# Four-layer transformer trunk with differential, gated-recurrent and sliding-window attention

A Trainium2 kernel in Tile, and a series of changes to it. Each change is traced through the code, then its result is given.

`run` walks four layers; each runs one attention method, `diff_attention`, `hgrn2` or `swa`, and then `ffn`. Dense projections are Python generators on `self.queue`: `fill` and `fill_to` step them between attention pieces, so TensorE has matmuls to run while VectorE and ScalarE do softmax and norms. For the projections, weights and activations are split into high and low F32R parts that are multiplied separately and summed in PSUM and, after `colmm`, by `join`. The PSUM pool has two tags, `mm` and `acc`, with four one-bank slots each; the attention projections use `mm`, while scores and `pv` outputs use `acc`. The scheduler derives waits from tile accesses, and a tile takes its slot at its first write, once an earlier holder's accesses have finished.

## The inputs

The reference program's inputs, by name, type and shape:

~~~text
x: float32 [1, 256, 1024]
p: float32 [4, 1, 256, 256]
rel_bias: float32 [32, 16]
hg_lower_bound: float32 [4, 1024]
da_w_in: float32 [2, 1024, 3072]
da_lambda: float32 [2, 4, 64]
da_subln: float32 [2, 128]
da_w_out: float32 [2, 1024, 1024]
hg_w_in: float32 [1, 1024, 4096]
hg_gnorm: float32 [1, 128]
hg_w_out: float32 [1, 1024, 1024]
sw_w_in: float32 [1, 1024, 1280]
sw_sinks: float32 [1, 16]
sw_w_out: float32 [1, 1024, 1024]
ln_g: float32 [4, 2, 1024]
ln_b: float32 [4, 2, 1024]
w_up: float32 [4, 1024, 4096]
w_down: float32 [4, 4096, 1024]
w_ple: float32 [4, 256, 1024]
w_ple_gate: float32 [4, 1024, 1024]
~~~

## The kernel

This version passes the check below. Parts that the changes do not touch are left out, as marked.

~~~python
import math
import numpy as np
import concourse.bass as bass
from concourse import mybir
from concourse.masks import make_identity
F32 = mybir.dt.float32
F32R = mybir.dt.float32r
BF16 = mybir.dt.bfloat16
U8 = mybir.dt.uint8
AF = mybir.ActivationFunctionType
ALU = mybir.AluOpType
PSUM = bass.MemoryType.PSUM
DRAM = bass.MemoryType.DRAM
P = 128
D = 1024
S = 256
KT = D // P
DEPTH = 4
ALPHA = (2 * DEPTH) ** 0.25
LN_EPS = 1e-5
RMS_EPS = 1e-6
NEG = -1.0e30
UL = 384
LEVELS = [1, 2, 4, 8, 16, 32, 64]
CH = 2048
HC = 1024
WBUF = 8
RBUF = 3
LS, LV, RV = 3, 2, 1
TAIL = 3
WARM = 10
NA = (2, 2, 3, 2)
def backward(ap):
    dims = [list(d) for d in ap.ap]
    step, n = dims[-1]
    dims[-1] = [-step, n]
    return bass.AP(ap.tensor, ap.offset + (n - 1) * step, dims)
class Weights:
    def __init__(self, tiles):
        self.tiles = tiles
    def sl(self, o, n):
        h, r = o // HC, o % HC
        return [t[h][:, r : r + n] for t in self.tiles]
class Tokens(list):
    def __init__(self, both):
        super().__init__([both[:, :, 0, :], both[:, :, 1, :]])
        self.both = both
class Trunk:
    def __init__(self, tc, ctx, ins, out):
# ... lines 50 to 59 left out
        self.cp = ec(tc.tile_pool(name="cp", bufs=1))
        self.wp = ec(tc.tile_pool(name="wp", bufs=1))
        self.hp = ec(tc.tile_pool(name="hp", bufs=1))
        self.sp = ec(tc.tile_pool(name="sp", bufs=4))
        self.ps = ec(tc.tile_pool(name="ps", bufs=4, space=PSUM))
        self.dr = ec(tc.tile_pool(name="dr", bufs=1, space=DRAM))
    def nm(self, s):
        self.n += 1
        return f"{s}_{self.n}"
    def mm_ps(self):
        return self.ps.tile([P, 512], F32, name=self.nm("mm"), tag="mm")
    def acc_ps(self):
        return self.ps.tile([P, 512], F32, name=self.nm("acc"), tag="acc")
    def push(self, gen):
        self.queue.append(gen)
        return gen
    def fill(self, us):
        while us > 0.05 and self.queue:
            try:
                us -= next(self.queue[0])
            except StopIteration:
                self.queue.pop(0)
    def fill_to(self, gen):
        while any(g is gen for g in self.queue):
            try:
                next(self.queue[0])
            except StopIteration:
                self.queue.pop(0)
    def fill_all(self):
        while self.queue:
            self.fill_to(self.queue[0])
    def split(self, hi, lo, src):
        return (
            self.nc.scalar.activation(hi, src, AF.Copy),
            self.nc.vector.tensor_tensor(lo, src, hi.bitcast(F32), op=ALU.subtract),
        )
    def mark(self, engine, r, lag):
        self.marks[engine].append((self.wpos + lag, r.ins.name))
    def behind(self, r, engine):
        for n, name in reversed(self.marks[engine]):
            if self.wpos > n:
                self.tc.add_manual_dep(
                    r.ins, name,
                    mybir.DependencyInfo(
                        mybir.DependencyClass.NoSync, mybir.DependencyReason.DATA
                    ),
                    reason="order",
                )
                break
    def raw(self, shape):
        return self.wp.tile(shape, F32, name=self.nm("wr"), tag="wr", bufs=RBUF)
    def preload(self, pieces=1):
        self.ahead.append(self.read_w(pieces))
    def load_w(self, pieces=1):
        return self.ahead.pop(0) if self.ahead else self.read_w(pieces)
    def read_w(self, pieces):
# ... lines 116 to 123 left out
        for o in range(0, CH, HC):
            for t, tag in zip(tiles, ("wh", "wl")):
                t.append(self.wp.tile([P, HC], F32R, name=self.nm(tag), tag=tag, bufs=WBUF))
            step = min(self.step, CH // pieces)
            for r in range(0, HC, step):
# ... lines 129 to 133 left out
                self.behind(b, "v")
        return Weights(tiles)
    def mm3(self, out, l, r, start, stop):
        mm = self.nc.tensor.matmul
        mm(out, l[0], r[0], start=start, stop=False)
        mm(out, l[0], r[1], start=False, stop=False)
        mm(out, l[1], r[0], start=False, stop=stop)
    def tokmm(self, out, hT, kts, blk, w, offs, start, stop, n=512):
        sl = slice(blk * P, blk * P + P)
        for i, kt in enumerate(kts):
            self.mm3(
                out, [x[:, kt, sl] for x in hT], w.sl(offs[i], n),
                start and i == 0, stop and i == len(kts) - 1,
            )
            yield 0.65 * n / 512
    def colmm(self, bank, hT, w, col, width):
        mm = self.nc.tensor.matmul
        ws = [w.sl(kt * width + col, P) for kt in range(KT)]
        for kt, (wh, _) in enumerate(ws):
            mm(bank, wh, hT.both[:, kt].rearrange("p a t -> p (a t)"), start=kt == 0, stop=False)
            yield 0.23
        for kt, (_, wl) in enumerate(ws):
            mm(bank[:, S:], wl, hT[0][:, kt, :], start=False, stop=kt == KT - 1)
            yield 0.12
    def join(self, out, bank, rev=False):
        x = self.wp.tile([P, S], F32, name=self.nm("cr"), tag="cr", bufs=2)
        self.nc.scalar.copy(x, bank[:, S:])
        views = [y.rearrange("p (b t) -> p b t", b=2) for y in (out, bank[:, :S], x)]
        if rev:
            views[1:] = [backward(y) for y in views[1:]]
        self.nc.vector.tensor_tensor(*views, op=ALU.add)
    def col2(self, hT, done):
        w = self.load_w()
        for c in range(2):
            ps = self.mm_ps()
            yield from self.colmm(ps, hT, w, c * P, 256)
            done(c, ps)
    def half(self, hT, evac, first=False):
        ws, ps = {}, {}
        order = [(0, 0), (0, 1), (1, 0), (1, 1)]
        if first:
            order = [(c, blk) for blk, c in order]
        for blk, c in order:
            if c not in ws:
                ws[c] = self.load_w(4 if first else 1)
            if c == 0:
                ps[blk] = self.mm_ps()
# ... lines 181 to 186 left out
    def part(self, hT, w, c, blk, pieces):
        for ps, (o, n) in pieces:
            yield from self.tokmm(
                ps, hT, (2 * c, 2 * c + 1), blk, w, (o, 1024 + o), c == 0, c == 3, n=n
            )
    def new_hT(self):
        t = self.hp.tile([P, KT, 2, S], F32R, name=self.nm("hT"), tag="hT", bufs=2)
        return Tokens(t)
    def load_x(self, blk, k, pool):
        xr = pool.tile([P, 4, P], F32, name=self.nm("qk"), tag="qk", bufs=4)
        self.nc.sync.dma_start(xr, self.ins["xT"][blk][:, k : k + 4])
        sl = slice(blk * P, blk * P + P)
        self.split(self.hT[0][:, k : k + 4, sl], self.hT[1][:, k : k + 4, sl], xr)
    def setup(self):
        nc, cp = self.nc, self.cp
        self.hT = self.new_hT()
        z = self.wp.tile([P, 512], BF16, name="z", tag="cr", bufs=2)
        nc.vector.memset(z, 0.0)
        pz = self.acc_ps()
        for _ in range(WARM):
            nc.tensor.matmul(pz, z[:, :P], z, start=True, stop=True)
        self.ident = cp.tile([P, P], F32, name="ident")
        make_identity(nc, self.ident)
        self.mhalf = cp.tile([P, 4], F32, name="mhalf")
        nc.gpsimd.memset(self.mhalf, -0.5)
    def bias_rows(self, pool):
        nc, cp, ins = self.nc, self.cp, self.ins
        rb = cp.tile([32, 16], F32, name="rb")
        oh = pool.tile([32, UL], F32, name=self.nm("aT"), tag="aT", bufs=6)
        nc.sync.dma_start(rb, ins["rel_bias"])
        nc.sync.dma_start(oh, ins["onehot"])
        mk = pool.tile([16, 2, UL], F32, name=self.nm("e"), tag="e", bufs=2)
        nc.sync.dma_start(mk, ins["bmask"].rearrange("a i -> (a i)").partition_broadcast(16))
        pu = self.acc_ps()
        nc.tensor.matmul(pu[:16, :UL], rb, oh, start=True, stop=True)
        self.ud = []
        for a in range(2):
            u = pool.tile([16, UL], F32, name=self.nm("aT"), tag="aT", bufs=6)
# ... lines 225 to 227 left out
            d = self.dr.tile([16, UL], F32, name=f"ud{a}")
            nc.sync.dma_start(d, u)
            self.ud.append(d)
    def setup3(self):
        self.h = [self.hp.tile([P, D], F32, name=f"h{b}") for b in range(2)]
        for b in range(2):
            self.nc.sync.dma_start(self.h[b], self.ins["x"][b * P : b * P + P, :])
    def bias_tile(self, pool):
        return pool.tile([P, 16, 256], F32, name=self.nm("bt"), tag="bt", bufs=1)
    def load_bias(self, bt, a, lo, hi):
        d = self.ud[a]
        src = bass.AP(d.tensor, d.offset + lo * UL, [[1, P], [UL, hi - lo], [1, 256]])
        self.nc.sync.dma_start(bt[:, lo:hi], src)
    def load_ln(self, i, j):
        g = self.hp.tile([P, D], F32, name=self.nm("lng"), tag="lng", bufs=1)
        b = self.hp.tile([P, D], F32, name=self.nm("lnb"), tag="lnb", bufs=1)
        self.nc.sync.dma_start(g, self.ins["ln_g"][i, j].partition_broadcast(P))
        self.nc.sync.dma_start(b, self.ins["ln_b"][i, j].partition_broadcast(P))
        return g, b
    def rpow(self, out, var, scale, eps):
        nc = self.nc
        n = var.shape[-1]
        t = self.sp.tile([P, n], F32, name=self.nm("rp"), tag=f"rp{n}")
        nc.vector.tensor_scalar(t, var, scale, eps, op0=ALU.mult, op1=ALU.add)
        nc.gpsimd.tensor_tensor(out, t, self.mhalf[:, :n], op=ALU.pow)
    def to_hT(self, src, blk, hT):
        nc = self.nc
        sl = slice(blk * P, blk * P + P)
        for hf in range(2):
            pt = self.mm_ps()
            for j in range(4):
                c = (hf * 4 + j) * P
                nc.tensor.transpose(pt[:, j * P : j * P + P], src[:, c : c + P], self.ident)
            ks = slice(hf * 4, hf * 4 + 4)
            pv = pt.rearrange("p (k t) -> p k t", k=4)
            self.split(hT[0][:, ks, sl], hT[1][:, ks, sl], pv)
    def layer_norm(self, blk, acc, gb):
        nc = self.nc
        h = self.h[blk]
        st = self.sp.tile([P, 2, 6], F32, name=self.nm("bs"), tag="bs")
# ... lines 268 to 271 left out
        mv = self.sp.tile([P, 2], F32, name=self.nm("mv"), tag="mv")
        nc.vector.bn_aggr(mv, st)
        rs = self.sp.tile([P, 1], F32, name=self.nm("rs"), tag="rs")
        self.rpow(rs, mv[:, 1:2], 1.0, LN_EPS)
        for hf in range(2):
            s = slice(hf * 512, hf * 512 + 512)
            nc.vector.scalar_tensor_tensor(
                h[:, s], h[:, s], mv[:, 0:1], gb[0][:, s], op0=ALU.subtract, op1=ALU.mult
            )
        for hf in range(2):
            s = slice(hf * 512, hf * 512 + 512)
            nc.vector.scalar_tensor_tensor(
                h[:, s], h[:, s], rs, gb[1][:, s], op0=ALU.mult, op1=ALU.add
            )
    def scores(self, qs, ks):
        ps = [[self.acc_ps() for _ in range(2)] for _ in range(2)]
        sc = [
            [[ps[b][m][:, i * (P + P * b) : (i + 1) * (P + P * b)] for b in range(2)]
             for m in range(2)]
            for i in range(2)
        ]
        for b in range(2):
            for i in range(2):
                for m in range(2):
                    r = slice(64 * m, 64 * m + 64)
                    self.nc.tensor.matmul(
                        sc[i][m][b], qs[i][r, b * P : b * P + P], ks[i][r, 0 : b * P + P],
                        start=True, stop=True,
                    )
        return sc
    def out_begin(self, oT):
        self.wo, self.po, self.oT = [], {}, oT
    def out_part(self, c, blk):
        def gen():
            if c == 0:
                self.po[blk] = [self.mm_ps() for _ in range(2)]
            if blk == 0:
                self.wo.append(self.load_w())
            yield from self.part(
                self.oT, self.wo[c], c, blk, list(zip(self.po[blk], ((0, 512), (512, 512))))
            )
        return self.push(gen())
    def out_end(self, i, later):
        self.fill_all()
        gb = self.load_ln(i, 0)
        hT = self.new_hT()
        self.layer_norm(0, self.po[0], gb)
        for c in later:
            self.out_part(c, 1)
        def norm1():
            self.layer_norm(1, self.po[1], gb)
            yield 0.0
        self.push(norm1())
        if self.pp is None:
            for p in self.ple(i):
                self.push(p)
        self.fill(5.9)
        self.to_hT(self.h[0], 0, hT)
        self.fill_all()
        self.hT = hT
    def ple(self, i):
# ... lines 333 to 335 left out
        def gen(blk):
            if blk == 0:
                pr = self.raw([P, 2, S])
                nc.sync.dma_start(pr, self.ins["pT"][i])
                for t in ("prh", "prl"):
                    ph.append(
                        self.wp.tile([P, 2, S], F32R, name=self.nm(t), tag=t, bufs=1)
# ... lines 343 to 345 left out
            pp = self.hp.tile([P, D], F32, name=self.nm("pp"), tag=f"pp{blk}")
            pps.append(pp)
            for hf in range(2):
                ps = self.mm_ps()
                yield from self.tokmm(
                    ps, ph, (0, 1), blk, w[0], (hf * 512, 1024 + hf * 512), True, True
                )
                nc.scalar.copy(pp[:, hf * 512 : hf * 512 + 512], ps)
        return [gen(0), gen(1)]
    def ffn(self, i, last):
        nc, tc = self.nc, self.tc
        hT = self.hT
        NJ = 16
        with tc.tile_pool(name=f"fp{i}", bufs=4) as fp:
            pad = fp.tile([P, 96], F32, name=self.nm("pad"), tag="pad", bufs=1)
            nc.gpsimd.memset(pad[:, :1], 0.0)
            us = {}
            def new_u(j):
                us[j] = [
                    fp.tile([P, 2, S], F32R, name=self.nm(t), tag=t, bufs=TAIL + 2)
                    for t in ("uh", "ul")
                ]
            def relu2(ps, n):
                r = fp.tile([P, 512], F32, name=self.nm("r"), tag="r", bufs=2)[:, :n]
                x = nc.scalar.activation(r, ps, AF.Relu)
                x = nc.vector.tensor_tensor(r, r, r, op=ALU.mult)
                self.mark("v", x, RV)
                return r
            wa = {}
            def up_tok(js, blk):
# ... lines 376 to 388 left out
                def fin():
                    for i, j in enumerate(js):
                        pt = self.mm_ps()
                        for c in range(2):
                            o = (2 * i + c) * P
                            nc.tensor.transpose(
                                pt[:, c * P : c * P + P], r[:, o : o + P], self.ident
                            )
                        sl = slice(blk * P, blk * P + P)
                        pv = pt[:, :256].rearrange("p (k t) -> p k t", k=2)
                        self.split(us[j][0][:, :, sl], us[j][1][:, :, sl], pv)
                fins.append(fin)
            def up(j):
                r = fp.tile([P, 512], F32, name=self.nm("r"), tag="r", bufs=2)
                def done(c, ps):
                    self.join(r[:, c * S : c * S + S], ps)
                yield from self.col2(hT, done)
                nc.vector.scalar_tensor_tensor(r, r, 0.0, r, op0=ALU.max, op1=ALU.mult)
                new_u(j)
                self.split(us[j][0], us[j][1], r.rearrange("p (k t) -> p k t", k=2))
# ... lines 409 to 424 left out
            def down(j, w, blk, hf):
                yield from self.tokmm(
                    acc[blk][hf], us[j], (0, 1), blk, w,
                    (hf * 512, 1024 + hf * 512), j == 0, j == NJ - 1,
                )
# ... lines 430 to 466 left out
            for blk in range(2):
# ... lines 468 to 471 left out
                pieces = list(zip(ps, cols))
                for group in (pieces,) if blk == 0 else [[x] for x in pieces]:
                    for c in range(4):
                        self.push(self.part(h2, wg[c], c, blk, group))
                if blk == 0:
                    self.fill(8.13)
                    self.to_hT(self.h[1], 1, h2)
                if blk == 1 and not last:
                    self.fill(4.05)
                    self.to_hT(self.h[0], 0, h3)
                self.fill_all()
                h, pp = self.h[blk], self.pp[blk]
                for acc1, (o, n) in pieces:
                    s = slice(o, o + n)
                    sg = fp.tile([P, 512], F32, name=self.nm("sg"), tag="sg", bufs=2)[:, :n]
                    nc.scalar.activation(sg, acc1, AF.Sigmoid)
                    nc.vector.tensor_tensor(sg, sg, pp[:, s], op=ALU.mult)
                    nc.vector.tensor_tensor(h[:, s], h[:, s], sg, op=ALU.add)
                    if last:
                        nc.sync.dma_start(self.out[blk * P : blk * P + P, s], h[:, s])
            self.hT = h3
            self.pp = None
    def finish_hT(self):
        self.fill(3.25)
        self.to_hT(self.h[1], 1, self.hT)
    def diff_attention(self, i):
        nc, tc, ins = self.nc, self.tc, self.ins
        j = i // 3
        lam_init = 0.8 - 0.6 * math.exp(-0.3 * i)
        spans = (slice(0, P), slice(P, 384))
        bspans = (slice(P, S), slice(0, S))
        with tc.tile_pool(name=f"ap{i}", bufs=2) as ap:
            hT = self.hT
            v = ap.tile([P, 2, D], F32, name=self.nm("v"), tag="v", bufs=1)
            def vhalf(hf, first=False):
                def evac(blk, ps):
                    nc.scalar.copy(v[:, blk, hf * 512 : hf * 512 + 512], ps)
                return self.push(self.half(hT, evac, first))
            v0 = vhalf(0, i == 0)
            if i > 0:
                self.finish_hT()
                bt = self.bias_tile(ap)
                self.load_bias(bt, 0, 0, 16)
            else:
                self.load_x(0, 0, ap)
                self.fill(2.6)
# ... lines 518 to 524 left out
            lamt = ap.tile([P, 4, 64], F32, name=self.nm("lam"), tag="lam", bufs=1)
# ... lines 526 to 528 left out
            sub = ap.tile([P, P], F32, name=self.nm("sub"), tag="sub", bufs=1)
            nc.sync.dma_start(sub, ins["da_subln"][j].partition_broadcast(P))
            ls = ap.tile([P, 2], F32, name=self.nm("ls"), tag="ls", bufs=1)
            lj = ap.tile([P, 64], F32, name=self.nm("lj"), tag="lj", bufs=1)
# ... lines 533 to 538 left out
            nlam = ap.tile([P, 1], F32, name=self.nm("nlam"), tag="nlam", bufs=1)
            nc.vector.tensor_tensor(nlam, ls[:, 1:2], ls[:, 0:1], op=ALU.subtract)
            nc.vector.tensor_scalar(nlam, nlam, -lam_init, None, op0=ALU.add)
            oT = self.new_hT()
            qks, es, aTs, recs, pos, osb = {}, {}, {}, {}, {}, {}
            def qk_gen(hd):
                def done(c, ps):
                    if c == 0:
                        qks[hd] = ap.tile([P, 2, S], F32, name=self.nm("qk"), tag="qk", bufs=4)
                    self.join(qks[hd][:, c, :], ps, c == 0)
                return self.push(self.col2(hT, done))
            def soft2(hd):
                qk = [qks.pop(hd), qks.pop(hd + 1)]
                sc = self.scores([x[:, 0] for x in qk], [x[:, 1] for x in qk])
                for i in range(2):
                    soft(hd + i, sc[i])
            def soft(hd, sc):
                e = ap.tile([P, 2, 384], F32, name=self.nm("e"), tag="e", bufs=2)
                mx = self.sp.tile([P, 2, 2], F32, name=self.nm("mx"), tag="mx")
                sm = self.sp.tile([P, 2, 2], F32, name=self.nm("sm"), tag="sm")
                for b, s in enumerate(spans):
                    for m in range(2):
                        nc.vector.tensor_tensor_reduce(
                            out=e[:, m, s], in0=sc[m][b], in1=bt[:, 2 * hd + m, bspans[b]],
                            op0=ALU.add, op1=ALU.max, scale=1.0, scalar=-3.0e38,
                            accum_out=mx[:, b, m : m + 1],
                        )
                self.mark('v', nc.vector.tensor_scalar(mx, mx, -0.125, None, op0=ALU.mult), LV)
                for m in range(2):
                    for b, s in enumerate(spans):
                        x = nc.scalar.activation(
                            e[:, m, s], e[:, m, s], AF.Exp, bias=mx[:, b, m : m + 1],
                            scale=0.125, accum_out=sm[:, b, m : m + 1],
                        )
                self.mark("s", x, LS)
                rec = self.sp.tile([P, 2, 2], F32, name=self.nm("rec"), tag="rec", bufs=8)
                nc.vector.reciprocal(rec, sm)
                cf = self.sp.tile([P, 2], F32, name=self.nm("cf"), tag="cf")
                nc.vector.scalar_tensor_tensor(
                    cf, rec[:, :, 1], nlam, sm[:, :, 0], op0=ALU.mult, op1=ALU.mult
                )
                for b, s in enumerate(spans):
                    nc.vector.scalar_tensor_tensor(
                        e[:, 0, s], e[:, 1, s], cf[:, b : b + 1], e[:, 0, s],
                        op0=ALU.mult, op1=ALU.add,
                    )
                es[hd], recs[hd] = e, rec
            def attT(hd):
                e = es.pop(hd)
                pt = self.mm_ps()
                for n in range(3):
                    s = slice(n * P, n * P + P)
                    nc.tensor.transpose(pt[:, s], e[:, 0, s], self.ident)
                aT = ap.tile([P, 384], F32, name=self.nm("aT"), tag="aT", bufs=6)
                nc.scalar.copy(aT, pt[:, :384])
                aTs[hd] = aT
            def pv(hd):
                aT, rec = aTs.pop(hd), recs.pop(hd)
                c = slice(hd * P, hd * P + P)
                po = self.acc_ps()
                mm = nc.tensor.matmul
                mm(po[:, 0:P], aT[:, 0:P], v[:, 0, c], start=True, stop=True)
                mm(po[:, P:S], aT[:, P:S], v[:, 0, c], start=True, stop=False)
                mm(po[:, P:S], aT[:, S:384], v[:, 1, c], start=False, stop=True)
                sq = self.sp.tile([P, 2], F32, name=self.nm("sq"), tag="sq")
                o = ap.tile([P, S], F32, name=self.nm("o"), tag="o", bufs=2)
                for b in range(2):
                    s = slice(b * P, b * P + P)
                    nc.scalar.activation(
                        o[:, s], po[:, s], AF.Square, scale=rec[:, b, 0:1],
                        accum_out=sq[:, b : b + 1],
                    )
                rs = self.sp.tile([P, 2], F32, name=self.nm("rs2"), tag="rs2")
                self.rpow(rs, sq, 1.0 / P, RMS_EPS)
                nc.vector.scalar_tensor_tensor(
                    rs, rs, 1.0 - lam_init, rec[:, :, 0], op0=ALU.mult, op1=ALU.mult
                )
                for b in range(2):
                    s = slice(b * P, b * P + P)
                    nc.vector.scalar_tensor_tensor(
                        o[:, s], po[:, s], rs[:, b : b + 1], sub, op0=ALU.mult, op1=ALU.mult
                    )
                osb[hd], pos[hd] = o, po
            def outT(hd):
                o, pt = osb.pop(hd), pos.pop(hd)
                for b in range(2):
                    s = slice(b * P, b * P + P)
                    nc.tensor.transpose(pt[:, S + b * P : S + b * P + P], o[:, s], self.ident)
                self.split(
                    *(x[:, hd, :].rearrange("p (b t) -> p b t", b=2) for x in oT),
                    backward(pt[:, S:].rearrange("p (b t) -> p b t", b=2)),
                )
            gens = [qk_gen(hd) for hd in range(8)]
            v1 = vhalf(1)
            self.fill_to(v0)
            if i == 0:
                bt = self.bias_tile(ap)
                self.load_bias(bt, 0, 0, 4)
            for hd in range(0, 8, 2):
                self.fill_to(gens[hd + 1])
                self.fill(2.93)
                if i == 0 and hd == 0:
                    self.load_bias(bt, 0, 4, 8)
                if i == 0 and hd == 2:
                    self.load_bias(bt, 0, 8, 16)
                    self.setup3()
                last = (hd - 2, hd - 1) if hd > 0 else ()
                for n in last:
                    attT(n)
                soft2(hd)
                self.fill(2.6)
                if 0 < hd <= 4:
                    pv(hd - 2)
                    self.fill(1.3)
                    pv(hd - 1)
                    self.fill(2.6)
                    for n in last:
                        outT(n)
            self.fill_to(v1)
            for n in (6, 7):
                attT(n)
            self.out_begin(oT)
            for c, blk in ((0, 0), (1, 0), (0, 1), (1, 1)):
                self.out_part(c, blk)
            pv(4)
            self.fill(1.3)
            pv(5)
            self.fill(1.3)
            pv(6)
            outT(4)
            self.fill(1.95)
            pv(7)
            outT(5)
            self.fill(1.63)
            outT(6)
            self.fill(1.3)
            outT(7)
            self.fill_all()
            self.out_part(2, 0)
            self.out_part(3, 0)
            self.out_end(i, (2, 3))
    def swa(self, i):
        nc, tc, ins = self.nc, self.tc, self.ins
        spans = (slice(0, P), slice(P, 384))
        bspans = (slice(P, S), slice(0, S))
        with tc.tile_pool(name=f"ap{i}", bufs=2) as ap:
            hT = self.hT
            for p in self.ple(i):
                self.push(p)
            self.finish_hT()
            oT = self.new_hT()
            kv = ap.tile([P, 2, S], F32, name=self.nm("kv"), tag="kv", bufs=1)
            v = ap.tile([P, 2, P], F32, name=self.nm("v"), tag="v", bufs=1)
            def kv_done(c, ps):
                self.join(kv[:, c, :], ps)
            kvg = self.push(self.col2(hT, kv_done))
            bt = self.bias_tile(ap)
            self.load_bias(bt, 1, 0, 16)
            sk = ap.tile([P, 16], F32, name=self.nm("sk"), tag="sk", bufs=1)
            nc.sync.dma_start(sk, ins["sw_sinks"][0].partition_broadcast(P))
            sk8 = ap.tile([P, 16], F32, name=self.nm("sk8"), tag="sk8", bufs=1)
            nc.vector.tensor_scalar(sk8, sk, 8.0, None, op0=ALU.mult)
            qs, es, aTs = {}, {}, {}
            def q_gen(c):
                def done(n, ps):
                    q = ap.tile([P, S], F32, name=self.nm("q"), tag="q", bufs=6)
                    self.join(q, ps, True)
                    qs[2 * c + n] = q
                return self.push(self.col2(hT, done))
            def soft2(a):
                sc = self.scores([qs.pop(a), qs.pop(a + 1)], [kv[:, 0]] * 2)
                for i in range(2):
                    soft(a + i, sc[i])
            def soft(a, sc):
                e = ap.tile([P, 2, 384], F32, name=self.nm("e"), tag="e", bufs=4)
                mx = self.sp.tile([P, 2, 2], F32, name=self.nm("mx"), tag="mx")
                sm = self.sp.tile([P, 2, 2], F32, name=self.nm("sm"), tag="sm")
                for b in range(2):
                    for g in range(2):
                        nc.vector.tensor_tensor_reduce(
                            out=e[:, g, spans[b]], in0=sc[g][b],
                            in1=bt[:, 8 * g + a, bspans[b]],
                            op0=ALU.add, op1=ALU.max, scale=1.0, scalar=-3.0e38,
                            accum_out=mx[:, b, g : g + 1],
                        )
                skb = [
                    t[:, a::8].unsqueeze(1).to_broadcast([P, 2, 2]) for t in (sk8, sk)
                ]
                nc.vector.tensor_tensor(mx, mx, skb[0], op=ALU.max)
                self.mark('v', nc.vector.tensor_scalar(mx, mx, -0.125, None, op0=ALU.mult), LV)
                se = self.sp.tile([P, 2, 2], F32, name=self.nm("se"), tag="se")
                nc.vector.tensor_tensor(se, mx, skb[1], op=ALU.add)
                for g in range(2):
                    for b, s in enumerate(spans):
                        nc.scalar.activation(
                            e[:, g, s], e[:, g, s], AF.Exp, bias=mx[:, b, g : g + 1],
                            scale=0.125, accum_out=sm[:, b, g : g + 1],
                        )
                self.mark("s", nc.scalar.activation(se, se, AF.Exp), LS)
                nc.vector.tensor_tensor(sm, sm, se, op=ALU.add)
                nc.vector.reciprocal(sm, sm)
                for g in range(2):
                    for b, s in enumerate(spans):
                        nc.vector.tensor_scalar(
                            e[:, g, s], e[:, g, s], sm[:, b, g : g + 1], None, op0=ALU.mult
                        )
                es[a] = e
            def attT(a):
                e = es.pop(a)
                aTs[a] = []
                for g in range(2):
                    pt = self.acc_ps()
                    for n in range(3):
                        s = slice(n * P, n * P + P)
                        nc.tensor.transpose(pt[:, s], e[:, g, s], self.ident)
                    t = ap.tile([P, 384], F32, name=self.nm("aT"), tag=f"aT{g}", bufs=3)
                    nc.scalar.copy(t, pt[:, :384])
                    aTs[a].append(t)
            def pv(a):
                aT = aTs.pop(a)
                po = self.acc_ps()
                mm = nc.tensor.matmul
                for g in range(2):
                    r = slice(64 * g, 64 * g + 64)
                    mm(po[r, 0:P], v[:, 0, r], aT[g][:, 0:P], start=True, stop=True)
                    mm(po[r, P:S], v[:, 0, r], aT[g][:, P:S], start=True, stop=False)
                    mm(po[r, P:S], v[:, 1, r], aT[g][:, S:384], start=False, stop=True)
                self.split(
                    *(x[:, a, :].rearrange("p (b t) -> p b t", b=2) for x in oT),
                    backward(po[:, :S].rearrange("p (b t) -> p b t", b=2)),
                )
            gens = [q_gen(c) for c in range(4)]
            self.fill_to(kvg)
            self.fill(2.6)
            pt = self.acc_ps()
            for b in range(2):
                s = slice(b * P, b * P + P)
                nc.tensor.transpose(pt[:, s], kv[:, 1, s], self.ident)
            nc.scalar.copy(v.rearrange("p a t -> p (a t)"), pt[:, :S])
            def pv2(a):
                pv(a)
                pv(a + 1)
            def attT2(a):
                attT(a)
                attT(a + 1)
            for a in range(0, 8, 2):
                self.fill_to(gens[a // 2])
                self.fill(1.3)
                if a > 2:
                    pv2(a - 4)
                if a == 6:
                    self.out_begin(oT)
                    for c, blk in ((0, 0), (1, 0), (0, 1)):
                        self.out_part(c, blk)
                soft2(a)
                self.fill(3.25)
                if a > 0:
                    attT2(a - 2)
            self.fill(1.3)
            pv2(4)
            self.fill(1.95)
            attT2(6)
            self.out_part(2, 0)
            self.fill(2.6)
            pv2(6)
            self.fill_all()
            self.out_part(3, 0)
            self.out_end(i, (1, 2, 3))
    def hgrn2(self, i):
        nc, tc, ins = self.nc, self.tc, self.ins
        with tc.tile_pool(name=f"ap{i}", bufs=2) as ap:
            hT = self.hT
            v = ap.tile([P, 2, D], F32, name=self.nm("v"), tag="v", bufs=1)
            sg = ap.tile([P, 2, D], F32, name=self.nm("sgt"), tag="sgt", bufs=1)
            def ihalf(hf):
                def evac(blk, ps):
                    nc.scalar.copy(v[:, blk, hf * 512 : hf * 512 + 512], ps)
                return self.push(self.half(hT, evac))
            i0 = ihalf(0)
            self.finish_hT()
            hl = ap.tile([P, DEPTH, KT], F32, name=self.nm("hl"), tag="hl", bufs=1)
            nc.sync.dma_start(hl, ins["hg_lb"])
            hm = ap.tile([P, KT], F32, name=self.nm("hm"), tag="hm", bufs=1)
# ... lines 822 to 831 left out
            lb = ap.tile([P, KT], F32, name=self.nm("lb"), tag="lb", bufs=1)
            ol = ap.tile([P, KT], F32, name=self.nm("ol"), tag="ol", bufs=1)
            for d in range(1, i + 1):
                if d == 1:
                    nc.vector.tensor_tensor(lb, hl[:, d, :], hm, op=ALU.mult)
                else:
                    nc.vector.tensor_tensor(ol, hl[:, d, :], hm, op=ALU.mult)
                    nc.vector.tensor_tensor(lb, lb, ol, op=ALU.add)
            nc.vector.tensor_scalar(ol, lb, -1.0, 1.0, op0=ALU.mult, op1=ALU.add)
            gn = ap.tile([P, P], F32, name=self.nm("gn"), tag="gn", bufs=1)
            nc.sync.dma_start(gn, ins["hg_gnorm"][0].partition_broadcast(P))
            NL = len(LEVELS)
            lmask = ap.tile([P, NL, 256], U8, name=self.nm("lm"), tag="lm", bufs=1)
# ... lines 845 to 849 left out
            )
            oT = self.new_hT()
            def ghalf(hf):
                def evac(blk, ps):
                    t = sg[:, blk, hf * 512 : hf * 512 + 512]
                    nc.scalar.activation(t, ps, AF.Sigmoid)
                    nc.vector.tensor_tensor(t, t, ps, op=ALU.mult)
                    t3 = t.rearrange("p (a d) -> p a d", a=4)
                    nc.vector.tensor_tensor(
                        t3, t3, gn.unsqueeze(1).to_broadcast([P, 4, P]), op=ALU.mult
                    )
                return self.push(self.half(hT, evac))
            qt, Qt, Kt, Ft, At, Xt, ot, pt_ = {}, {}, {}, {}, {}, {}, {}, {}
            def qf_gen(pr):
                qt[pr] = ap.tile([P, 2, S], F32, name=self.nm("hq"), tag="hq")
                Ft[pr] = ap.tile([P, 2, S], F32, name=self.nm("f"), tag="f")
                for a in range(2):
                    hd = 2 * pr + a
                    def done(c, ps):
                        x = ap.tile([P, S], F32, name=self.nm("sig"), tag="sig", bufs=3)
                        self.join(x, ps)
                        if c == 0:
                            y = ap.tile([P, S], F32, name=self.nm("sig"), tag="sig", bufs=3)
                            nc.scalar.activation(y, x, AF.Sigmoid)
                            nc.vector.tensor_tensor(qt[pr][:, a, :], x, y, op=ALU.mult)
                        else:
                            nc.scalar.activation(x, x, AF.Sigmoid)
                            nc.vector.tensor_scalar(
                                Ft[pr][:, a, :], x, ol[:, hd : hd + 1], lb[:, hd : hd + 1],
                                op0=ALU.mult, op1=ALU.add,
                            )
                    yield from self.col2(hT, done)
                Qt[pr] = ap.tile([P, 2, S], F32, name=self.nm("QP"), tag="QP")
                Kt[pr] = ap.tile([P, 2, S], F32, name=self.nm("KS"), tag="KS")
                nc.vector.tensor_scalar(Kt[pr], Ft[pr], -1.0, 1.0, op0=ALU.mult, op1=ALU.add)
                nc.vector.tensor_tensor(Qt[pr], qt[pr], Ft[pr], op=ALU.mult)
            def decay(pr):
                q, QP, KS, f = qt.pop(pr), Qt.pop(pr), Kt.pop(pr), Ft.pop(pr)
                A = ap.tile([P, 4, P], F32, name=self.nm("A"), tag="A", bufs=3)
# ... lines 889 to 900 left out
                T = f.rearrange("p a t -> p (a t)")
                for lv, h in enumerate(LEVELS):
# ... lines 903 to 931 left out
                    if h < 64:
                        T2 = ap.tile([P, n2], F32, name=self.nm("T"), tag=f"T{h}")
                        nc.vector.tensor_tensor(T2, Tv[:, :, 0], Tv[:, :, 1], op=ALU.mult)
                        T = T2
# ... lines 936 to 951 left out
                AX = ap.tile([P, 2, P], F32, name=self.nm("AX"), tag="AX", bufs=3)
                nc.scalar.copy(AX.rearrange("p a t -> p (a t)"), px[:, :S])
                At[pr], Xt[pr] = A, AX
            def pv(pr):
                A, AX = At.pop(pr), Xt.pop(pr)
                po = self.acc_ps()
                mm = nc.tensor.matmul
                for a in range(2):
                    c = slice((2 * pr + a) * P, (2 * pr + a) * P + P)
                    o0 = po[:, 2 * a * P : 2 * a * P + P]
                    o1 = po[:, (2 * a + 1) * P : (2 * a + 1) * P + P]
                    mm(o0, A[:, 2 * a, :], v[:, 0, c], start=True, stop=True)
                    mm(o1, AX[:, a, :], v[:, 0, c], start=True, stop=False)
                    mm(o1, A[:, 2 * a + 1, :], v[:, 1, c], start=False, stop=True)
                o = ap.tile([P, 4, P], F32, name=self.nm("o"), tag="o")
                sq = self.sp.tile([P, 4], F32, name=self.nm("sq4"), tag="sq4")
                for n in range(4):
                    nc.scalar.activation(
                        o[:, n, :], po[:, n * P : n * P + P], AF.Square, accum_out=sq[:, n : n + 1]
                    )
                rs = self.sp.tile([P, 4], F32, name=self.nm("rs4"), tag="rs4")
                self.rpow(rs, sq, 1.0 / P, RMS_EPS)
                ot[pr] = (o, po, rs)
            def norm(pr):
                o, po, rs = ot[pr]
                for a in range(2):
                    c = slice((2 * pr + a) * P, (2 * pr + a) * P + P)
                    for b in range(2):
                        n = 2 * a + b
                        nc.vector.scalar_tensor_tensor(
                            o[:, n, :], po[:, n * P : n * P + P], rs[:, n : n + 1], sg[:, b, c],
                            op0=ALU.mult, op1=ALU.mult,
                        )
            def outT(pr):
                o, _, _ = ot.pop(pr)
                pt = self.acc_ps()
                for n in range(4):
                    nc.tensor.transpose(pt[:, n * P : n * P + P], o[:, n, :], self.ident)
                ks = slice(2 * pr, 2 * pr + 2)
                self.split(oT[0][:, ks, :], oT[1][:, ks, :], pt.rearrange("p (k t) -> p k t", k=2))
# ... lines 992 to 1026 left out
    def run(self, depth=DEPTH):
        self.setup()
        for i in range(depth):
            self.step = 512
            (self.diff_attention, self.hgrn2, self.swa)[i % 3](i)
            self.step = HC
            self.ffn(i, i == depth - 1)
def build(tc, ins, out, depth=DEPTH):
    from contextlib import ExitStack
    with ExitStack() as ctx:
        Trunk(tc, ctx, ins, out).run(depth)
def _cols(w, cols):
    return w[:, cols].reshape(KT, P, len(cols)).transpose(1, 0, 2).reshape(P, -1)
def _half(w):
    t = w.reshape(2, 4, P, 512).transpose(0, 2, 1, 3).reshape(2, P, CH)
    return [t[0], t[1]]
def _rows(w):
    t = w.reshape(-1, 2, P, D).transpose(0, 2, 1, 3).reshape(-1, P, CH)
    return [x for x in t]
def _ffn_chunks(up, down, gate, na):
    def upc(j):
        return _cols(up, np.arange(256 * j, 256 * j + 256))
# ... lines 1049 to 1074 left out
            def qf(hd):
                return _cols(w, np.concatenate([hd * 128 + r128, 1024 + hd * 128 + r128]))
# ... lines 1077 to 1127 left out
def kernel(**inputs):
# ... lines 1129 to 1134 left out
    for name, arr in packed.items():
        arrays[f"in_{name}_dram"] = arr
        aps[name] = nc.dram_tensor(
            f"in_{name}_dram", arr.shape, mybir.dt.from_np(arr.dtype), kind="ExternalInput"
        ).ap()
    out = nc.dram_tensor("out_0_dram", (1, S, D), F32, kind="ExternalOutput").ap()
# ... lines 1141 to 1145 left out
~~~

## The check

Each version is built for the chip and then run in the instruction-level simulator with its race detector on. The run must end, and the outputs must be finite and agree with the reference within bounds. A version can fail by a data race (a PSUM bank conflict among them), a semaphore race, a deadlock, NaN or inf, wrong values, a read of memory that it has not written, or a refusal by the build. The simulator fills memory that was never written with NaN and refuses most reads of bytes that still belong to an earlier tile. Tile gives a tile its slot at its first write; tiles of one tag take their slots in the order in which the code first writes them, while other ready work may be reordered; a deadlock over slots is found when the kernel is built.

## Change 1, to the kernel above

~~~diff
--- before.py
+++ after.py
@@ -705,18 +705,21 @@
                     self.join(q, ps, True)
                     qs[2 * c + n] = q
                 return self.push(self.col2(hT, done))
-            def soft2(a):
-                sc = self.scores([qs.pop(a), qs.pop(a + 1)], [kv[:, 0]] * 2)
-                for i in range(2):
-                    soft(a + i, sc[i])
-            def soft(a, sc):
-                e = ap.tile([P, 2, 384], F32, name=self.nm("e"), tag="e", bufs=4)
+            def soft(a):
+                q = qs.pop(a)
+                e = ap.tile([P, 2, 384], F32, name=self.nm("e"), tag="e", bufs=3)
                 mx = self.sp.tile([P, 2, 2], F32, name=self.nm("mx"), tag="mx")
                 sm = self.sp.tile([P, 2, 2], F32, name=self.nm("sm"), tag="sm")
-                for b in range(2):
-                    for g in range(2):
+                scs = [self.acc_ps() for _ in range(2)]
+                rows = [slice(64 * g, 64 * g + 64) for g in range(2)]
+                for sc, r in zip(scs, rows):
+                    nc.tensor.matmul(sc[:, 0:P], q[r, 0:P], kv[r, 0, 0:P], start=True, stop=True)
+                for sc, r in zip(scs, rows):
+                    nc.tensor.matmul(sc[:, P:384], q[r, P:S], kv[r, 0, :], start=True, stop=True)
+                for g, sc in enumerate(scs):
+                    for b in range(2):
                         nc.vector.tensor_tensor_reduce(
-                            out=e[:, g, spans[b]], in0=sc[g][b],
+                            out=e[:, g, spans[b]], in0=sc[:, spans[b]],
                             in1=bt[:, 8 * g + a, bspans[b]],
                             op0=ALU.add, op1=ALU.max, scale=1.0, scalar=-3.0e38,
                             accum_out=mx[:, b, g : g + 1],
@@ -775,33 +778,28 @@
                 s = slice(b * P, b * P + P)
                 nc.tensor.transpose(pt[:, s], kv[:, 1, s], self.ident)
             nc.scalar.copy(v.rearrange("p a t -> p (a t)"), pt[:, :S])
-            def pv2(a):
-                pv(a)
-                pv(a + 1)
-            def attT2(a):
-                attT(a)
-                attT(a + 1)
-            for a in range(0, 8, 2):
-                self.fill_to(gens[a // 2])
+            for a in range(8):
+                if a % 2 == 0:
+                    self.fill_to(gens[a // 2])
                 self.fill(1.3)
-                if a > 2:
-                    pv2(a - 4)
-                if a == 6:
-                    self.out_begin(oT)
-                    for c, blk in ((0, 0), (1, 0), (0, 1)):
-                        self.out_part(c, blk)
-                soft2(a)
+                soft(a)
                 self.fill(3.25)
+                if a > 1:
+                    pv(a - 2)
+                self.fill(0.65)
                 if a > 0:
-                    attT2(a - 2)
+                    attT(a - 1)
+            self.out_begin(oT)
+            for c, blk in ((0, 0), (1, 0), (0, 1)):
+                self.out_part(c, blk)
+            self.fill(3.9)
+            pv(6)
             self.fill(1.3)
-            pv2(4)
-            self.fill(1.95)
-            attT2(6)
+            attT(7)
+            self.fill(2.6)
+            pv(7)
+            self.fill_all()
             self.out_part(2, 0)
-            self.fill(2.6)
-            pv2(6)
-            self.fill_all()
             self.out_part(3, 0)
             self.out_end(i, (1, 2, 3))
     def hgrn2(self, i):
~~~

In `swa`, the change replaces the paired `soft2`/`scores` path with a `soft` called once per `a` that fills two `acc` tiles, cuts `e` to three buffers, and reorders the `pv`, `attT` and `out_part` calls. Two things are to be checked: whether score matmuls on different row groups always write different PSUM banks, and whether every `acc` and `e` slot is released by readers issued before the write that reuses it.

`scs = [self.acc_ps() for _ in range(2)]` makes one `[P, 512]` F32 tile, one 2 KiB bank, per `g`. Both loops over `zip(scs, rows)` pair `scs[0]` with partitions 0-63 of `q` and `kv`, and `scs[1]` with 64-127. Each bank receives columns 0:128 and 128:384, 1536 bytes in all. Each score tile is therefore written by one row group only. The second `start=True` in a bank clears written-bits, not data, so the first block stays.

`soft` takes two `acc` tiles, `attT` two and `pv` one. Each is read inside the function that writes it, by `tensor_tensor_reduce`, `nc.scalar.copy` or `self.split`; `col2` and `out_part` use `mm_ps`. No `acc` tile outlives its call, so four slots suffice.

`soft(a)` precedes `attT(a - 1)`, so two `e` tiles are live. With three slots, `e` of `soft(a)` needs that of `soft(a - 3)`, whose transposes `attT` issued in iteration `a - 2`. The parts pushed before `pv(6)` read what `pv(0)` to `pv(3)` write only, all written by then.

Verdict: it passes the check.

Result: the version passed the check.

## Change 2, to the kernel above

~~~diff
--- before.py
+++ after.py
@@ -290,14 +290,14 @@
              for m in range(2)]
             for i in range(2)
         ]
-        for b in range(2):
-            for i in range(2):
-                for m in range(2):
-                    r = slice(64 * m, 64 * m + 64)
-                    self.nc.tensor.matmul(
-                        sc[i][m][b], qs[i][r, b * P : b * P + P], ks[i][r, 0 : b * P + P],
-                        start=True, stop=True,
-                    )
+        for i, m, b in (
+            (0, 0, 0), (0, 1, 1), (1, 0, 0), (0, 0, 1), (1, 1, 1), (1, 0, 1), (0, 1, 0), (1, 1, 0)
+        ):
+            r = slice(64 * m, 64 * m + 64)
+            self.nc.tensor.matmul(
+                sc[i][m][b], qs[i][r, b * P : b * P + P], ks[i][r, 0 : b * P + P],
+                start=True, stop=True,
+            )
         return sc
     def out_begin(self, oT):
         self.wo, self.po, self.oT = [], {}, oT
~~~

The change replaces the nested loops in `scores` with an explicit list of eight `(i, m, b)` triples, which issues the same matmuls in a different order. Two things are to be checked: whether the list covers each block of `sc` exactly once with no bank shared by both values of `m`, and whether the new first-write order of the four `acc` tiles lets each obtain its slot.

The triples are 000, 011, 100, 001, 111, 101, 010 and 110 as `(i, m, b)`: eight different values of the eight possible. Block `sc[i][m][b]` lies in `ps[b][m]`, at columns 0:128 and 128:256 for `b = 0`, 0:256 and 256:512 for `b = 1`. The same `m` picks the bank and `r`, so `ps[0][0]` and `ps[1][0]` are written from partitions 0-63 only, the other two from 64-127 only. Every matmul is a complete group, so a later `start=True` in its bank spoils no sum.

First writes now come as `ps[0][0]`, `ps[1][1]`, `ps[1][0]`, `ps[0][1]`, and all four `acc` slots are needed. In `diff_attention` the loop's `pv` tiles reach `outT` in the same iteration, before the next `soft2`; `pv(4)` comes after the loop. In `swa`, `pv` and `attT` read their own `acc` tiles. Score tiles of an earlier call are read by `soft`. All these readers precede the call and depend on none of its matmuls, so every slot comes free in either order.

Verdict: it passes the check.

Result: the version passed the check.

## Change 3, on top of change 2

~~~diff
--- before.py
+++ after.py
@@ -284,9 +284,9 @@
                 h[:, s], h[:, s], rs, gb[1][:, s], op0=ALU.mult, op1=ALU.add
             )
     def scores(self, qs, ks):
-        ps = [[self.acc_ps() for _ in range(2)] for _ in range(2)]
+        x, y, z = [self.acc_ps() for _ in range(3)]
         sc = [
-            [[ps[b][m][:, i * (P + P * b) : (i + 1) * (P + P * b)] for b in range(2)]
+            [(x[:, (2 * i + m) * P : (2 * i + m) * P + P], (z, y)[m][:, i * S : i * S + S])
              for m in range(2)]
             for i in range(2)
         ]
~~~

The change makes `scores` use three `acc` tiles instead of four, placing all four `b = 0` blocks in `x` and the `b = 1` blocks in `z` and `y`. Two things are to be checked: whether the eight column ranges are disjoint and stay inside their banks, and whether matmuls from the two row groups that write `x` are never in flight together.

In `x` the blocks start at `(2 * i + m) * P`, which is 0, 128, 256 and 384, each 128 wide. In `z` and `y` they are 0:256 and 256:512. The ranges in each tile are disjoint and none passes column 512, the edge of a 2 KiB bank, so the first place holds.

`z` receives only `m = 0` and `y` only `m = 1`, but `x` receives both. The first and third matmuls, `(0, 0, 0)` and `(1, 0, 0)`, write `x` from partitions 0-63. The seventh, `(0, 1, 0)`, writes columns 128:256 of `x` from partitions 64-127. Its operands come from `qs[0]` and `ks[0]`, already awaited by the first matmul, and `soft` reads nothing until `scores` returns.

The three matmuls between go to `z`, `y` and `z`: they are spacing, not a wait. The Trainium skill's "PSUM — Partial Sum Buffer" says different row tiles may not access one bank together and leaves that synchronisation to software; disjoint columns do not help. The seventh matmul therefore races the third on `x`, in the first call from `diff_attention`.

Verdict: it fails with a data race.

Result: the version failed with a data race.

~~~text
PsumBankConflict: PSUM bank conflict (core 0): PE WRITE(acc_61_378) and the earlier PE WRITE(acc_61_378) both use PSUM bank 1, partitions 0-31, and nothing orders them: the earlier instruction is PE instruction #153 and engine PE is only synchronized with PE instructions through #133. PSUM collision: two Tensor Engine matmuls from different row tiles (stationary operands at SBUF partitions 0 and 64, tiling mode 64x128) write the same PSUM bank quadrant (partitions 0-127 and 0-127) without ordering. The PE array runs different row tiles of one tiling mode concurrently; on trn2 this is NRT error 1004 (PSUM_COLLISION) at 4 or more fp32 columns per matmul and silently wrong sums at 1-2 columns. Order the two with a semaphore wait, or put them on different banks. (neuron-cc's scheduler fences such pairs, in a pass concourse does not run; Tile serializes the accesses to each PSUM bank.)
[cut]
~~~

## Change 4, on top of change 1

~~~diff
--- before.py
+++ after.py
@@ -193,7 +193,7 @@
         t = self.hp.tile([P, KT, 2, S], F32R, name=self.nm("hT"), tag="hT", bufs=2)
         return Tokens(t)
     def load_x(self, blk, k, pool):
-        xr = pool.tile([P, 4, P], F32, name=self.nm("qk"), tag="qk", bufs=4)
+        xr = pool.tile([P, 4, P], F32, name=self.nm("qk"), tag="qk", bufs=3)
         self.nc.sync.dma_start(xr, self.ins["xT"][blk][:, k : k + 4])
         sl = slice(blk * P, blk * P + P)
         self.split(self.hT[0][:, k : k + 4, sl], self.hT[1][:, k : k + 4, sl], xr)
@@ -544,22 +544,28 @@
             def qk_gen(hd):
                 def done(c, ps):
                     if c == 0:
-                        qks[hd] = ap.tile([P, 2, S], F32, name=self.nm("qk"), tag="qk", bufs=4)
+                        qks[hd] = ap.tile([P, 2, S], F32, name=self.nm("qk"), tag="qk", bufs=3)
                     self.join(qks[hd][:, c, :], ps, c == 0)
                 return self.push(self.col2(hT, done))
-            def soft2(hd):
-                qk = [qks.pop(hd), qks.pop(hd + 1)]
-                sc = self.scores([x[:, 0] for x in qk], [x[:, 1] for x in qk])
-                for i in range(2):
-                    soft(hd + i, sc[i])
-            def soft(hd, sc):
+            def soft(hd):
+                qk = qks.pop(hd)
                 e = ap.tile([P, 2, 384], F32, name=self.nm("e"), tag="e", bufs=2)
                 mx = self.sp.tile([P, 2, 2], F32, name=self.nm("mx"), tag="mx")
                 sm = self.sp.tile([P, 2, 2], F32, name=self.nm("sm"), tag="sm")
-                for b, s in enumerate(spans):
-                    for m in range(2):
+                scs = [self.acc_ps() for _ in range(2)]
+                rows = [slice(64 * m, 64 * m + 64) for m in range(2)]
+                for sc, r in zip(scs, rows):
+                    nc.tensor.matmul(
+                        sc[:, 0:P], qk[r, 0, 0:P], qk[r, 1, 0:P], start=True, stop=True
+                    )
+                for sc, r in zip(scs, rows):
+                    nc.tensor.matmul(
+                        sc[:, P:384], qk[r, 0, P:S], qk[r, 1, :], start=True, stop=True
+                    )
+                for m, sc in enumerate(scs):
+                    for b, s in enumerate(spans):
                         nc.vector.tensor_tensor_reduce(
-                            out=e[:, m, s], in0=sc[m][b], in1=bt[:, 2 * hd + m, bspans[b]],
+                            out=e[:, m, s], in0=sc[:, s], in1=bt[:, 2 * hd + m, bspans[b]],
                             op0=ALU.add, op1=ALU.max, scale=1.0, scalar=-3.0e38,
                             accum_out=mx[:, b, m : m + 1],
                         )
@@ -633,30 +639,27 @@
             self.fill_to(v0)
             if i == 0:
                 bt = self.bias_tile(ap)
-                self.load_bias(bt, 0, 0, 4)
-            for hd in range(0, 8, 2):
-                self.fill_to(gens[hd + 1])
+                self.load_bias(bt, 0, 0, 2)
+            for hd in range(8):
+                self.fill_to(gens[hd])
                 self.fill(2.93)
                 if i == 0 and hd == 0:
-                    self.load_bias(bt, 0, 4, 8)
-                if i == 0 and hd == 2:
-                    self.load_bias(bt, 0, 8, 16)
+                    self.load_bias(bt, 0, 2, 6)
+                if i == 0 and hd == 1:
+                    self.load_bias(bt, 0, 6, 16)
+                if i == 0 and hd == 3:
                     self.setup3()
-                last = (hd - 2, hd - 1) if hd > 0 else ()
-                for n in last:
-                    attT(n)
-                soft2(hd)
+                soft(hd)
+                if hd > 0:
+                    attT(hd - 1)
                 self.fill(2.6)
-                if 0 < hd <= 4:
-                    pv(hd - 2)
-                    self.fill(1.3)
+                if 0 <= hd - 2 < 4:
+                    outT(hd - 2)
+                if 0 <= hd - 1 < 4:
                     pv(hd - 1)
-                    self.fill(2.6)
-                    for n in last:
-                        outT(n)
+            self.fill(0)
+            attT(7)
             self.fill_to(v1)
-            for n in (6, 7):
-                attT(n)
             self.out_begin(oT)
             for c, blk in ((0, 0), (1, 0), (0, 1), (1, 1)):
                 self.out_part(c, blk)
~~~

In `diff_attention`, the change handles one head per iteration with two `acc` score tiles, cuts `qk` to three buffers, and reschedules `load_bias`, `attT`, `pv` and `outT`. Two things are to be checked: whether three `qk` slots cover every tile that `fill` lets `qk_gen` write ahead of `soft`, and whether `acc` slots suffice while `pos` holds a bank from `pv` until `outT`.

One `colmm` yields 8 × 0.23 + 8 × 0.12 = 2.80, twice per head. After `fill_to(gens[hd])`, `fill(2.93)` spends 2.80 on the next head and has 0.13 left; the next step calls `done`, which first writes `qks[hd + 1]`, and yields 0.23. `fill(2.6)` then spends 2.57 and stops at 0.03. Before `soft(hd)`, no heads but `hd` and `hd + 1` are live. Head `hd + 3` is written in iteration `hd + 2`, after the matmuls reading head `hd`, so three slots cover it. `load_x` also says `bufs=3`, and its own `split` reads `xr`.

`soft` takes two `acc` tiles and reads both itself. `pv(n)` runs in iteration `n + 1` and `outT(n)` in `n + 2`, after `soft(n + 2)`: one held plus two makes three of four. `outT(hd - 2)` precedes `pv(hd - 1)`. The tail holds heads 4, 5 and 6, and `outT(4)` precedes `pv(7)`.

`scs[m]` takes one row group only. `e` keeps two slots: `e` of head `hd` needs that of head `hd - 2`, whose transposes `attT` issued in iteration `hd - 1`. In layer 0, bias rows 0:2, 2:6 and 6:16 are each loaded before the heads that read them.

Verdict: it passes the check.

Result: the version passed the check.
